# Rebalanced side-projection filler in the RWKV tile loop, and batched one-hot construction with GpSimd gating in the dense-gate build

A Trainium2 kernel in raw Bass, reviewed for correctness before it was run.

## The reference

~~~python
import jax, jax.numpy as jnp
from jax import lax
import numpy as np
D_MODEL = 2048
BATCH = 1
SEQ = 512
DEPTH = 1
MLSTM_HEADS = 4
MLSTM_DK = 256
MLSTM_DV = 256
MLSTM_CONV = 4
MLSTM_CHUNK = 64
RWKV_HEADS = 16
RWKV_HEAD = 64
RWKV_WIDTH = RWKV_HEADS * RWKV_HEAD
W_LORA = 96
A_LORA = 96
G_LORA = 256
PEER_HEADS = 8
N_KEYS = 128
N_EXPERTS = N_KEYS * N_KEYS
PEER_TOPK = 16
D_KEY = 256
EXPERT_BLOCK = 128
RMS_EPS = 1e-6
GN_EPS = 64e-5
L2_EPS = 1e-12
MLSTM_QK = MLSTM_HEADS * MLSTM_DK
MLSTM_V = MLSTM_HEADS * MLSTM_DV
MLSTM_COLS = 2 * MLSTM_QK + 2 * MLSTM_V + 2 * MLSTM_HEADS
RWKV_COLS = 3 * RWKV_WIDTH + W_LORA + A_LORA + G_LORA
GATE_COLS = 2 * D_MODEL
D_IN = MLSTM_COLS + RWKV_COLS + GATE_COLS
kernel_name = "hybrid_mlstm_rwkv7_peer_block"
def rms_norm(x, gain):
    xf = x.astype(jnp.float32)
    y = xf * lax.rsqrt(jnp.mean(xf * xf, axis=-1, keepdims=True) + RMS_EPS)
    return (y * gain.astype(jnp.float32)).astype(x.dtype)
def split_columns(p, sizes):
    offsets = np.cumsum(np.array(sizes))[:-1].tolist()
    return jnp.split(p, offsets, axis=-1)
def token_shift(p):
    return jnp.pad(p, ((0, 0), (1, 0), (0, 0)))[:, :-1]
def causal_depthwise_conv(p, w):
    K, C = w.shape
    return lax.conv_general_dilated(
        p, w[:, None, :].astype(p.dtype), window_strides=(1,), padding=[(K - 1, 0)],
        dimension_numbers=('NWC', 'WIO', 'NWC'), feature_group_count=C)
def mlstm_chunkwise(q, k, v, ig, lf):
    B, H, T, DK = q.shape
    DV = v.shape[-1]
    L = MLSTM_CHUNK
    NC = T // L
    q = q * DK ** -0.5
    causal = jnp.tril(jnp.ones((L, L), dtype=bool))
    def chunks(t):
        return jnp.moveaxis(t.reshape(B, H, NC, L, *t.shape[3:]), 2, 0)
    def step(carry, xs):
        C, n, m = carry
        qc, kc, vc, igc, lfc = xs
        b = jnp.cumsum(lfc, axis=-1)
        dmat = b[..., :, None] - b[..., None, :] + igc[..., None, :]
        dmat = jnp.where(causal, dmat, -jnp.inf)
        inter = b + m[..., None]
        m_t = jnp.maximum(inter, jnp.max(dmat, axis=-1))
        s = jnp.einsum('bhtd,bhsd->bhts', qc, kc) * jnp.exp(dmat - m_t[..., None])
        w_inter = jnp.exp(inter - m_t)
        num = (jnp.einsum('bhts,bhsv->bhtv', s, vc)
               + w_inter[..., None] * jnp.einsum('bhtd,bhdv->bhtv', qc, C))
        den = jnp.sum(s, axis=-1) + w_inter * jnp.einsum('bhtd,bhd->bht', qc, n)
        h = num / jnp.maximum(jnp.abs(den), jnp.exp(-m_t))[..., None]
        g_end = b[..., -1:] - b + igc
        m_new = jnp.maximum(b[..., -1] + m, jnp.max(g_end, axis=-1))
        decay = jnp.exp(b[..., -1] + m - m_new)
        ws = jnp.exp(g_end - m_new[..., None])
        C_new = decay[..., None, None] * C + jnp.einsum('bhsd,bhsv->bhdv', kc * ws[..., None], vc)
        n_new = decay[..., None] * n + jnp.einsum('bhsd,bhs->bhd', kc, ws)
        return (C_new, n_new, m_new), h
    init = (jnp.zeros((B, H, DK, DV), jnp.float32),
            jnp.zeros((B, H, DK), jnp.float32),
            jnp.zeros((B, H), jnp.float32))
    _, h = lax.scan(step, init, tuple(chunks(t) for t in (q, k, v, ig, lf)))
    return jnp.moveaxis(h, 0, 2).reshape(B, H, T, DV)
def mlstm_branch(p, conv_w, b_i, b_f):
    B, T, _ = p.shape
    qk, v, o, i_pre, f_pre = split_columns(p, (2 * MLSTM_QK, MLSTM_V, MLSTM_V, MLSTM_HEADS, MLSTM_HEADS))
    qk = jax.nn.silu(causal_depthwise_conv(qk, conv_w))
    q, k = jnp.split(qk, 2, axis=-1)
    def heads(t):
        return t.reshape(B, T, MLSTM_HEADS, -1).transpose(0, 2, 1, 3).astype(jnp.float32)
    ig = (i_pre + b_i).astype(jnp.float32).transpose(0, 2, 1)
    lf = jax.nn.log_sigmoid((f_pre + b_f).astype(jnp.float32)).transpose(0, 2, 1)
    h = mlstm_chunkwise(heads(q), heads(k), heads(v), ig, lf)
    h = h.transpose(0, 2, 1, 3).reshape(B, T, MLSTM_V).astype(p.dtype)
    return jax.nn.sigmoid(o) * h
def wkv7_scan(r, decay, k, v, aa, bb):
    B, T, H, N = r.shape
    xs = tuple(jnp.moveaxis(t, 1, 0) for t in (r, decay, k, v, aa, bb))
    def step(S, inp):
        r_t, w_t, k_t, v_t, a_t, b_t = inp
        sa = jnp.einsum('bhvk,bhk->bhv', S, a_t)
        S = (S * w_t[:, :, None, :] + sa[..., None] * b_t[:, :, None, :]
             + v_t[..., None] * k_t[:, :, None, :])
        return S, jnp.einsum('bhvk,bhk->bhv', S, r_t)
    _, y = lax.scan(step, jnp.zeros((B, H, N, N), jnp.float32), xs)
    return jnp.moveaxis(y, 0, 1)
def rwkv7_branch(p, mu, w0, w2, a0, a2, g2, k_k, k_a, r_k, ln_w, ln_b):
    B, T, _ = p.shape
    p = p + (token_shift(p) - p) * mu
    r, k, v, wl, al, gl = split_columns(p, (RWKV_WIDTH, RWKV_WIDTH, RWKV_WIDTH, W_LORA, A_LORA, G_LORA))
    w = -jax.nn.softplus(-(w0 + jnp.tanh(wl) @ w2).astype(jnp.float32)) - 0.5
    decay = jnp.exp(-jnp.exp(w))
    a = jax.nn.sigmoid((a0 + al @ a2).astype(jnp.float32))
    g = jax.nn.sigmoid(gl) @ g2
    def heads(t):
        return t.astype(jnp.float32).reshape(B, T, RWKV_HEADS, RWKV_HEAD)
    kk = heads(k * k_k)
    kk = kk / jnp.maximum(jnp.sqrt(jnp.sum(kk * kk, axis=-1, keepdims=True)), L2_EPS)
    k = k.astype(jnp.float32) * (1.0 + (a - 1.0) * k_a)
    rh, kh, vh = heads(r), heads(k), heads(v)
    y = wkv7_scan(rh, heads(decay), kh, vh, -kk, kk * heads(a))
    mean = jnp.mean(y, axis=-1, keepdims=True)
    var = jnp.mean(jnp.square(y - mean), axis=-1, keepdims=True)
    y = ((y - mean) * lax.rsqrt(var + GN_EPS)).reshape(B, T, RWKV_WIDTH)
    y = y * ln_w.astype(jnp.float32) + ln_b.astype(jnp.float32)
    bonus = jnp.sum(rh * kh * r_k.astype(jnp.float32), axis=-1, keepdims=True) * vh
    y = y + bonus.reshape(B, T, RWKV_WIDTH)
    return y.astype(p.dtype) * g
def peer_ffn(xn, w_query, sub_keys, expert_u, expert_v):
    B, T, D = xn.shape
    NT = B * T
    xt = xn.reshape(NT, D)
    q = (xt @ w_query).reshape(NT, PEER_HEADS, 2, D_KEY // 2).astype(jnp.float32)
    s = jnp.einsum('nhpd,pkd->nhpk', q, sub_keys.astype(jnp.float32))
    v1, i1 = lax.top_k(s[:, :, 0], PEER_TOPK)
    v2, i2 = lax.top_k(s[:, :, 1], PEER_TOPK)
    cand = (v1[..., :, None] + v2[..., None, :]).reshape(NT, PEER_HEADS, PEER_TOPK * PEER_TOPK)
    best, ci = lax.top_k(cand, PEER_TOPK)
    e1 = jnp.take_along_axis(i1, ci // PEER_TOPK, axis=-1)
    e2 = jnp.take_along_axis(i2, ci % PEER_TOPK, axis=-1)
    idx = e1 * N_KEYS + e2
    gate = jax.nn.softmax(best, axis=-1)
    NB = NT // EXPERT_BLOCK
    HK = PEER_HEADS * PEER_TOPK
    xb = xt.reshape(NB, EXPERT_BLOCK, D)
    ib = idx.reshape(NB, EXPERT_BLOCK, HK)
    gb = gate.reshape(NB, EXPERT_BLOCK, HK)
    def block(args):
        xc, ic, gc = args
        act = jax.nn.gelu(jnp.einsum('cd,ced->ce', xc, expert_u[ic]), approximate=False)
        return jnp.einsum('ce,ced->cd', (gc * act).astype(xc.dtype), expert_v[ic])
    return lax.map(block, (xb, ib, gb)).reshape(B, T, D)
def setup_inputs(seed: int = 0) -> dict:
    key = jax.random.key(seed)
    ks = jax.random.split(key, 32)
    L = DEPTH
    def nrm(k, shape, scale):
        return jax.random.normal(k, shape, jnp.float32) * scale
    return {
        "x": nrm(ks[0], (BATCH, SEQ, D_MODEL), 1.0),
        "norm_mix_gain": 1.0 + nrm(ks[1], (L, D_MODEL), 0.05),
        "w_in": nrm(ks[2], (L, D_MODEL, D_IN), D_MODEL ** -0.5),
        "mlstm_conv": nrm(ks[3], (L, MLSTM_CONV, 2 * MLSTM_QK), MLSTM_CONV ** -0.5),
        "mlstm_b_i": nrm(ks[4], (L, MLSTM_HEADS), 0.1),
        "mlstm_b_f": jnp.linspace(3.0, 6.0, MLSTM_HEADS, dtype=jnp.float32)[None] + nrm(ks[5], (L, MLSTM_HEADS), 0.1),
        "rwkv_mu": jax.random.uniform(ks[6], (L, RWKV_COLS), jnp.float32),
        "rwkv_w0": nrm(ks[7], (L, RWKV_WIDTH), 0.5),
        "rwkv_w2": nrm(ks[8], (L, W_LORA, RWKV_WIDTH), W_LORA ** -0.5),
        "rwkv_a0": nrm(ks[9], (L, RWKV_WIDTH), 0.1),
        "rwkv_a2": nrm(ks[10], (L, A_LORA, RWKV_WIDTH), A_LORA ** -0.5),
        "rwkv_g2": nrm(ks[11], (L, G_LORA, RWKV_WIDTH), G_LORA ** -0.5),
        "rwkv_k_k": 0.85 + nrm(ks[12], (L, RWKV_WIDTH), 0.1),
        "rwkv_k_a": 1.0 + nrm(ks[13], (L, RWKV_WIDTH), 0.1),
        "rwkv_r_k": nrm(ks[14], (L, RWKV_HEADS, RWKV_HEAD), 0.1),
        "rwkv_ln_w": 1.0 + nrm(ks[15], (L, RWKV_WIDTH), 0.05),
        "rwkv_ln_b": nrm(ks[16], (L, RWKV_WIDTH), 0.01),
        "proj_mlstm": nrm(ks[17], (L, MLSTM_V, D_MODEL), MLSTM_V ** -0.5),
        "proj_rwkv": nrm(ks[18], (L, RWKV_WIDTH, D_MODEL), RWKV_WIDTH ** -0.5),
        "w_out": nrm(ks[19], (L, D_MODEL, D_MODEL), D_MODEL ** -0.5),
        "norm_ffn_gain": 1.0 + nrm(ks[20], (L, D_MODEL), 0.05),
        "peer_w_query": nrm(ks[21], (L, D_MODEL, PEER_HEADS * D_KEY), D_MODEL ** -0.5),
        "peer_sub_keys": nrm(ks[22], (L, 2, N_KEYS, D_KEY // 2), (D_KEY // 2) ** -0.5),
        "peer_u": nrm(ks[23], (L, N_EXPERTS, D_MODEL), D_MODEL ** -0.5),
        "peer_v": nrm(ks[24], (L, N_EXPERTS, D_MODEL), 0.5 * PEER_HEADS ** -0.5),
        "norm_final_gain": 1.0 + nrm(ks[25], (D_MODEL,), 0.05),
    }
def reference(x, norm_mix_gain, w_in, mlstm_conv, mlstm_b_i, mlstm_b_f, rwkv_mu, rwkv_w0, rwkv_w2,
              rwkv_a0, rwkv_a2, rwkv_g2, rwkv_k_k, rwkv_k_a, rwkv_r_k, rwkv_ln_w, rwkv_ln_b,
              proj_mlstm, proj_rwkv, w_out, norm_ffn_gain, peer_w_query, peer_sub_keys,
              peer_u, peer_v, norm_final_gain):
    h = x
    for l in range(DEPTH):
        xn = rms_norm(h, norm_mix_gain[l])
        p = xn @ w_in[l]
        p_m, p_r, p_g = split_columns(p, (MLSTM_COLS, RWKV_COLS, GATE_COLS))
        y_m = mlstm_branch(p_m, mlstm_conv[l], mlstm_b_i[l], mlstm_b_f[l])
        y_r = rwkv7_branch(p_r, rwkv_mu[l], rwkv_w0[l], rwkv_w2[l], rwkv_a0[l], rwkv_a2[l],
                           rwkv_g2[l], rwkv_k_k[l], rwkv_k_a[l], rwkv_r_k[l], rwkv_ln_w[l], rwkv_ln_b[l])
        g_m, g_r = jnp.split(jax.nn.sigmoid(p_g), 2, axis=-1)
        mixed = g_m * (y_m @ proj_mlstm[l]) + g_r * (y_r @ proj_rwkv[l])
        h = h + mixed @ w_out[l]
        h = h + peer_ffn(rms_norm(h, norm_ffn_gain[l]), peer_w_query[l], peer_sub_keys[l],
                         peer_u[l], peer_v[l])
    return rms_norm(h, norm_final_gain)
_drawn_inputs = setup_inputs
def setup_inputs(seed=0):
    import zlib
    import numpy as np
    out = dict(_drawn_inputs(seed))
    spreads = {}
    factors = {'mlstm_b_i': 8.0,
     'rwkv_a0': 3.249,
     'rwkv_k_k': 5.373,
     'rwkv_ln_w': 3.296,
     'rwkv_ln_b': 8.0,
     'norm_ffn_gain': 2.74}
    for name, (base, spread) in spreads.items():
        noise = np.random.default_rng([zlib.crc32(name.encode()), seed]).standard_normal(out[name].shape)
        drawn = base * np.exp(spread * noise) if base else spread * noise
        out[name] = __import__('jax').numpy.asarray(drawn.astype(out[name].dtype))
    for name, factor in factors.items():
        out[name] = (out[name] * factor).astype(out[name].dtype)
    return out
~~~

## The kernel before

This version passed the check below.

Parts that the change does not touch are left out, as marked.

~~~python
from contextlib import ExitStack
import concourse.bass as bass
from concourse import mybir
from concourse.alu_op_type import AluOpType as ALU
F32 = mybir.dt.float32
F32R = mybir.dt.float32r
BF16 = mybir.dt.bfloat16
U32 = mybir.dt.uint32
ACT = mybir.ActivationFunctionType
AX = mybir.AxisListType
P = 128
T = 512
TT = T // P
D = 2048
KT = D // P
CH = 64
NCH = T // CH
RJ = 1024 // P
MH = 4
HEADS, TOPK, NKEYS = 8, 16, 128
DECAY = float(2.718281828459045 ** -0.5)
RMS_EPS, GN_EPS, L2_EPS = 1e-6, 64e-5, 1e-12
LEVELS = [1, 2, 4, 8, 16, 32]
N_LORA = 4
N_SIDE = 4
U_RWKV = N_LORA
U_MLSTM = U_RWKV + (4 + N_SIDE) * RJ
U_MIX = U_MLSTM + 6 * MH
U_OUT = U_MIX + KT
U_QUERY = U_OUT + KT
GROUPS = NKEYS // 2
AHEAD = HEADS + 4
U_TAIL = U_QUERY + 4 * HEADS
N_TAIL = 6
U_PEER = U_TAIL + 2 * (AHEAD - HEADS)
U_SCORED = U_PEER + 2 * (AHEAD - 1)
N_UNITS = U_PEER + 2 * GROUPS + 2 * (GROUPS - AHEAD)
F_TR, F_INTRA, F_X0, F_LEVEL, F_W, F_G, F_U, F_S = 2, 2, 2, 4, 2, 2, 3, 2
C_RP, N_RP = 0, 10
C_LMU = C_RP + RJ * N_RP
C_BI = C_LMU + N_LORA
C_CONV = C_BI + 2
C_GAIN = C_CONV + 16 * 4
N_PAR = C_GAIN + 3 * KT
class Steps:
    def __init__(self, eng, sem):
        self.eng, self.sem, self.base, self.n = eng, sem, 0, 0
# ... lines 48 to 54 left out
    def leave(self, times):
        base, n, per = self.kept
        assert self.n == per, f"steps in the loop's body: {self.n}"
        self.base, self.n = base, n + per * times
def own(eng, ins, sem, value):
    ins.then_inc(sem, 1)
    eng.wait_ge(sem, value)
def build(nc, stream, lora_w, params, x_t, keys_t, out_t):
    dram = lambda name, shape: nc.dram_tensor(name, shape, F32, kind="Internal").ap()
# ... lines 64 to 69 left out
    GB = 16
    GT = T // GB
    gate_d = dram("gates_scratch", (GB, P, NKEYS, GT))
    ctx = ExitStack()
    with ctx:
        stack = [ctx]
        sb = lambda name, shape, dt=F32: stack[-1].enter_context(nc.sbuf_tensor(name, shape, dt))
        sem = lambda name: ctx.enter_context(nc.semaphore(name))
        ps = ctx.enter_context(nc.psum_tensor("ps", [P, 8, 512], F32))
# ... lines 79 to 104 left out
        AR = sb("AR", [P, 2, T]); Bt = sb("Bt", [P, T]); Kt = sb("Kt", [P, T])
        Vn = sb("Vn", [P, TT, P]); Bn = sb("Bn", [P, TT, P]); Kn = sb("Kn", [P, TT, P]); An = sb("An", [P, TT, P])
        WT = sb("WT", [P, T]); Gn = sb("Gn", [P, 2, TT, CH]); Un = sb("Un", [P, TT, 2, CH])
# ... lines 108 to 116 left out
        X = over[:, 8:10, :].rearrange("p n (a t) -> p (n a) t", a=4)
        XT = over[:, 10:12, :].rearrange("p n (a t) -> p (n a) t", a=4)
        Z = over[:, 12:14, :].rearrange("p n (a t) -> p (n a) t", a=4)
        Mb = over[:, 14:16, :].rearrange("p n (a t) -> p (n a) t", a=4)
        AKVf = over[:, 12:14, :].rearrange("p n t -> p (n t)")
        AKV = AKVf[:, 0:T].rearrange("p (h n c) -> p h n c", h=2, n=TT)
# ... lines 123 to 128 left out
        QK = sb("QK", [P, 4, T])
        Dm = sb("Dm", [P, TT, T])
        Vm = sb("Vm", [P, TT, 256])
        SD = sb("SD", [P, TT, T])
# ... lines 133 to 143 left out
        H = sb("H", [P, KT, T])
# ... lines 145 to 151 left out
        EGT = sb("EGT", [P, 3, T])
        stack.append(ExitStack())
        EG = sb("EG", [P, 3, TT, P])
        keys = sb("keys", [P, 2, P])
        qsb = sb("qsb", [P, 2, T])
        ssb = sb("ssb", [P, 2, TT, P]); srep = sb("srep", [P, P])
        v16 = sb("v16", [P, 2, TT, TOPK]); i16 = sb("i16", [P, 2, TT, TOPK], U32); if16 = sb("if16", [P, 2, TT, TOPK])
        cand = sb("cand", [P, 256]); crep = sb("crep", [P, 256])
        best = sb("best", [P, TT, TOPK]); ci = sb("ci", [P, TT, TOPK], U32)
        chi = sb("chi", [P, 2, TT, TOPK], U32); chf = sb("chf", [P, 2, TT, TOPK])
        eq = sb("eq", [P, TOPK, TOPK])
        ex = sb("ex", [P, TT, TOPK]); sm = sb("sm", [P, 2, TT])
        subphase()
        OH = 16
        POOL_OH = 7
        oh2 = sb("oh2", [P, OH, P]); oh1 = sb("oh1", [P, OH, P]); key2 = sb("key2", [P, 16])
        stage = [sb(f"stage{s}", [P, NKEYS, GT]) for s in range(2)]
        stack.pop().close()
        subphase()
        gt = sb("gt", [P, 2, 2, T]); act_ = sb("act_", [P, 2, 2, T])
        gah = [sb(f"gah{s}", [P, 2, T], F32R) for s in range(2)]
        gal = [sb(f"gal{s}", [P, 2, T], F32R) for s in range(2)]
        sq3 = sb("sq3", [P, 2, T]); sum3 = sb("sum3", [P, T]); rstd3 = sb("rstd3", [P, T])
        stack.pop().close()
        stack.pop().close()
# ... lines 177 to 179 left out
        consts = sem("consts")
        passed = sem("passed")
        pool_step, dve_step, act_step = sem("pool_step"), sem("dve_step"), sem("act_step")
        sq_ready, sq_used, sq_summed, sum_ready, var_sum = (sem(n) for n in ("sq_ready", "sq_used", "sq_summed", "sum_ready", "var_sum"))
# ... lines 184 to 203 left out
        den_ready, hm_ready, ym_ready, ym_stored, og_in, og_used = sem("den_ready"), sem("hm_ready"), sem("ym_ready"), sem("ym_stored"), sem("og_in"), sem("og_used")
        yr_in, yrh_ready, yrl_ready = [sem("yr_in0"), sem("yr_in1")], sem("yrh_ready"), sem("yrl_ready")
        ym_in, ymh_ready, yml_ready = [sem(f"ym_in{h}") for h in range(MH - 1)], sem("ymh_ready"), sem("yml_ready")
        sg_in, mix_ready = [sem("sg_in0"), sem("sg_in1")], sem("mix_ready")
        mh_ready, ml_ready, h_in, h_ready = sem("mh_ready"), sem("ml_ready"), sem("h_in"), sem("h_ready")
        pre_ready, pre_in = sem("pre_ready"), [sem("pre_in0"), sem("pre_in1")]
        pre_stored = [sem("pre_stored0"), sem("pre_stored1")]
        q_saved, key_scores, ssb_saved, sel_done = sem("q_saved"), sem("key_scores"), sem("ssb_saved"), sem("sel_done")
        best_ready, ex_ready, routed, egt_ready, egt_saved = sem("best_ready"), sem("ex_ready"), sem("routed"), sem("egt_ready"), sem("egt_saved")
        oh1_ready, key2_ready, oh2p_ready, oh2d_ready, dense_saved, oh_used = sem("oh1_ready"), sem("key2_ready"), sem("oh2p_ready"), sem("oh2d_ready"), sem("dense_saved"), sem("oh_used")
        gates_stored = [sem("gates_stored0"), sem("gates_stored1")]
        gt_in, gelu_ready, ga_ready, gah_ready, gal_ready = [sem("gt_in0"), sem("gt_in1")], sem("gelu_ready"), sem("ga_ready"), sem("gah_ready"), sem("gal_ready")
        out_ready, out_added, last_ready, out_stored = sem("out_ready"), sem("out_added"), sem("last_ready"), sem("out_stored")
        rp = lambda j, c: par[:, bass.ds(j * N_RP + c, 1)]
        def load_unit(sp, n, s, first=False):
            if not first:
                sp.wait_ge(w_lo, n - 1)
            sp.dma_start(raw[s][:, :], stream[bass.ds(n, 1)].rearrange("a p n -> p (a n)")).then_inc(w_loaded[s], 16)
        def split_hi(act, n, s, first=False):
            act.wait_ge(w_loaded[s], 8 * n + 16 - 8 * s)
            if not first:
                act.wait_ge(w_used, n - 1)
            act.activation(wh[s][:, :], raw[s][:, :], ACT.Copy).then_inc(w_hi, 1)
# ... lines 227 to 229 left out
        def products(pe, dst, s, k, n, h, l, kx, start, stop):
# ... lines 231 to 233 left out
            return pe.matmul(dst, w_l, h[:, kx, :], start=False, stop=stop)
        def unit(pe, n, s, dst, k0=0, k1=KT):
            if k0 == 0:
                pe.wait_ge(w_lo, n + 1)
# ... lines 238 to 241 left out
        class Filler:
            def __init__(self, pe, n, units, waits):
                self.pe, self.n, self.units, self.at, self.waits = pe, n, units, 0, waits
            def __call__(self, m):
                for _ in range(m):
                    c, k = divmod(self.at, KT)
                    if c < self.units:
                        if k == 0:
                            self.waits(c)
                        unit(self.pe, self.n + c, c % 2, bank(6 + c % 2), k, k + 1)
                        self.at += 1
# ... lines 253 to 264 left out
        def _(sp):
# ... lines 266 to 273 left out
            def load_lora(j):
                sp.dma_start(lw[:, :, :], lora_w[bass.ds(j, 1)].rearrange("a p c n -> p (a c) n")).then_inc(lw_in, 16)
            for c in range(4):
                load_unit(sp, U_RWKV + c, c % 2)
# ... lines 278 to 299 left out
            def load_merge(d, dd):
                for c in range(2):
                    sp.dma_start(sgm[:, dd, c, :], sg_d[bass.ds(2 * d + dd + KT * c, 1)].rearrange("a p t -> p (a t)")).then_inc(sg_in[dd], 16)
            for dd in range(2):
                load_unit(sp, U_MIX + dd, dd)
# ... lines 305 to 333 left out
        def _(pool):
# ... lines 335 to 389 left out
                    split_lo(pool, U_MLSTM + 4 + 2 * h + c, c)
            for n in range(2):
                for c in range(4 * n, 4 * n + 4):
                    pool.wait_ge(yrh_ready, c + 1)
                    pool.tensor_tensor(yl_r[:, c, :], yrraw[c % 2][:, :], yh_r[:, c, :].bitcast(F32), ALU.subtract).then_inc(yrl_ready, 1)
                split_lo(pool, U_MIX + n, n)
            with pool.Fori(0, (U_TAIL + N_TAIL - U_MIX) // 2) as h:
                for c in range(2):
                    split_lo(pool, U_MIX + 2 + 2 * h + c, c)
            def onehots(i, first=False):
                if not first:
                    pool.wait_ge(oh2p_ready, POOL_OH * i)
                own(pool, pool.tensor_copy(key2[:, :], EGT[:, 1, bass.ds(16 * i, 16)]), key2_ready, i + 1)
                for u in range(1, 2 * POOL_OH, 2):
                    if not first:
                        pool.wait_ge(oh_used, 16 * i + u - OH + 1)
                        pool.sem_inc(passed, 1)
                    pool.tensor_scalar(oh2[:, u, :], iota128[:, :], key2[:, u:u + 1], None, ALU.is_equal).then_inc(oh2p_ready, 1)
            pool.wait_ge(egt_saved, 3)
            onehots(0, first=True)
            with pool.Fori(1, T // 16) as i:
                onehots(i)
            with pool.Fori(0, (N_UNITS - U_TAIL - N_TAIL - 2) // 2) as h:
                for c in range(2):
                    split_lo(pool, U_TAIL + N_TAIL + 2 + 2 * h + c, c)
        @block.scalar
        def _(act):
            step = Steps(act, act_step)
            st = {"norms": 0}
            def square(Hs, sq, k):
                act.activation(sq[:, k % 2, :], Hs[:, k, :], ACT.Square).then_inc(sq_ready, 1)
            def norm_act(nt):
                m = st["norms"]; st["norms"] += 1
                act.wait_ge(var_ready, m + 1)
                act.activation(rstd_of(m), rstd_of(m), ACT.Sqrt).then_inc(std_ready, 1)
                if nt is not None:
                    for k in range(KT):
                        act.wait_ge(nt_ready, m * KT + k + 1)
                        act.activation(xh[:, k, :], nt[:, k % 2, :], ACT.Copy).then_inc(nh_ready, 1)
            rstd_of = lambda m: (rstd1, rstd2, rstd3)[m][:, :]
            for k in range(KT):
                act.wait_ge(x_in[k // 4], 16)
# ... lines 432 to 464 left out
            def act_o(j, saved, stored):
                act_side(tile_unit(j, 3), 1, og_d[bass.ds(j, 1)], saved, stored)
            def act_gate(j, c, n, last=0):
                stored = 2 * j + c // 2
                act_side(n, c % 2, sg_d[bass.ds(4 * j + c, 1)], 5 * j + 3 - last + c,
                         stored + j + 2 - last if c % 2 else stored)
            def act_prep(j, a):
# ... lines 472 to 475 left out
                act.wait_ge(cs_ready, j + 1)
                act.activation(E1, cs, ACT.Exp, scale=-DECAY)
                act.activation(E2, cs, ACT.Exp, scale=DECAY)
                act.activation(E0, E0, ACT.Exp, scale=-DECAY).then_inc(exps_ready, 1)
                a(0)
                act.wait_ge(kksum_ready, j + 1)
                act.activation(t1, bank(3), ACT.Sqrt).then_inc(kknorm_ready, 1)
                a(1)
            def act_b(j, follow):
                act.wait_ge(tr_ready, 4 * j + 2)
                act.activation(Vn[:, :, :].rearrange("p a b -> p (a b)"), bank(0), ACT.Copy).then_inc(tr_savedA, 1)
                act.activation(Bn[:, :, :].rearrange("p a b -> p (a b)"), bank(1), ACT.Copy).then_inc(tr_savedA, 1)
                follow(F_TR + 4 * F_INTRA)
                for q in range(2):
                    act.wait_ge(x0_ready, 2 * j + q + 1)
                    act.activation(X[:, 4 * q:4 * q + 4, :], bank(q), ACT.Copy).then_inc(x0_saved, 1)
                follow(F_X0)
                for n in range(1, len(LEVELS)):
                    follow(F_LEVEL)
                    if n < len(LEVELS) - 1:
                        for q in range(2):
                            act.wait_ge(xx_ready, 2 * (4 * j + n - 1) + q + 1)
                            act.activation(X[:, 4 * q:4 * q + 4, :], bank(2 + q), ACT.Copy).then_inc(x_saved, 1)
                    follow(F_LEVEL)
                act.wait_ge(wt_ready, j + 1)
                act.activation(WT[:, :], bank(0), ACT.Copy).then_inc(wt_saved, 1)
                follow(F_W)
                act.wait_ge(g_ready, j + 1)
                act.activation(Gn[:, :, :, :], ps[:, 2:4, :].rearrange("p b (n c) -> p b n c", n=TT)[:, :, :, 0:CH], ACT.Copy).then_inc(g_saved, 1)
                follow(F_G)
                for c in range(NCH):
                    follow(F_U)
                    follow(F_S)
                act.wait_ge(s_saved, NCH * j + NCH)
                act.wait_ge(y_ready, j + 1)
                act.activation(ysb[:, :], bank(0), ACT.Copy).then_inc(y_saved, 1)
                act.wait_ge(yvar_ready, j + 1)
                act.activation(ysq[:, :], bank(5), ACT.Sqrt, scale=1.0 / CH, bias=cst[:, 1:2]).then_inc(ystd_ready, 1)
                act.wait_ge(yo_ready, j + 1)
                act.dma_start(yr_d[bass.ds(j, 1)].rearrange("a p t -> p (a t)"), ysb[:, :]).then_inc(yr_stored, 16)
            for s in range(2):
                act.sem_inc(sg_stored[s], 16)
            for c in range(3):
                act_a(0, c, first=True)
            act_o(0, 1, 0)
            with act.Fori(1, RJ) as i:
                def save(c):
                    if c == 0:
                        act_a(i, 2)
                    elif c == 1:
                        act_o(i, 5 * i - 3, 3 * i - 2)
                    else:
                        act_gate(i - 1, c - 2, tile_unit(i, c + 2))
                act_prep(i - 1, lambda c: act_a(i, c))
                act_b(i - 1, Follower(6, save))
                act.wait_ge(yr_stored, 16 * (i - 1) + 16)
# ... lines 532 to 561 left out
            def silu(h, c):
                act.wait_ge(conv_ready, 4 * h + c + 1)
                act.activation(QK[:, c, :], cacc[:, c % 2, :], ACT.Silu).then_inc(qk_ready, 1)
            def save_v(h, first=False, between=None):
                n = U_MLSTM + 6 * h
                act.wait_ge(w_used, n + 5)
# ... lines 568 to 589 left out
            def act_att_store(h):
                act.wait_ge(ym_ready, h + 1)
                act.dma_start(ym_d[bass.ds(2 * h, 2)].rearrange("a p t -> p a t"), ymo[:, :, :]).then_inc(ym_stored, 16)
            def load_og(h):
                act.dma_start(og[:, :, :], og_d[bass.ds(2 * h, 2)].rearrange("a p t -> p a t")).then_inc(og_in, 16)
            for c in range(2):
                save_pc(0, c, first=True)
# ... lines 597 to 625 left out
            def act_mix(d, dd):
                split_hi(act, U_MIX + 2 * d + dd + 2, dd)
                act.wait_ge(mix_ready, 2 * d + dd + 1)
                act.activation(xh[:, bass.ds(2 * d + dd, 1), :].rearrange("p a t -> p (a t)"), mxo[:, dd, :], ACT.Copy).then_inc(mh_ready, 1)
            with act.Fori(0, KT // 2) as d:
                for dd in range(2):
# ... lines 632 to 641 left out
            def act_ahead(e, s, n):
                act.wait_ge(w_used, n + 1)
                act.wait_ge(pre_stored[s], 8 * e + 16 - 8 * s)
                own(act, act.activation(preb[:, s, :], bank(4 + s), ACT.Gelu), pre_ready, e + 1)
                act.dma_start(act_d[bass.ds(e, 1)].rearrange("a p t -> p (a t)"), preb[:, s, :]).then_inc(pre_stored[s], 16)
                split_hi(act, n + 2, s)
            def act_route(h, first=False):
# ... lines 649 to 674 left out
            for m in range(3):
                act.wait_ge(egt_ready, m + 1)
                act.activation(EGT[:, m, :], bank(4 + m), ACT.Copy).then_inc(egt_saved, 1)
            def act_dense(b, s, first=False):
                if not first:
                    act.wait_ge(gates_stored[s], 8 * b - 8 * s)
                with act.Fori(0, GT // 16) as q:
                    for c in range(4):
                        act.wait_ge(oh_used, GT * b + 16 * q + 4 * c + 4)
                        act.activation(stage[s][:, :, bass.ds(16 * q + 4 * c, 4)].rearrange("p e t -> p t e"),
                                       bank(c).rearrange("p (t e) -> p t e", t=4), ACT.Copy).then_inc(dense_saved, 1)
                act.wait_ge(dense_saved, (GT // 4) * (b + 1))
                act.dma_start(gate_d[bass.ds(b, 1)].rearrange("a p e t -> p (a e t)"),
                              stage[s][:, :, :].rearrange("p e t -> p (e t)")).then_inc(gates_stored[s], 16)
# ... lines 689 to 695 left out
            def load_group(g, s, ahead):
                for e in range(2):
                    act.dma_start(gt[:, s, e, :].rearrange("p (b t) -> p b t", b=GB),
                                  gate_d[:, :, bass.ds(2 * g + e, 1), :].rearrange("b p a t -> p b (a t)")).then_inc(gt_in[s], 16)
                if ahead:
                    act.dma_start(act_[:, s, :, :], act_d[bass.ds(2 * g, 2)].rearrange("a p t -> p a t")).then_inc(pre_in[s], 16)
            def act_halves(g, s):
                for e in range(2):
# ... lines 704 to 751 left out
        def _(dve):
# ... lines 753 to 905 left out
            SC = [(2, 0), (3, 0), (4, 0), (3, 384)]
# ... lines 907 to 991 left out
            with dve.Fori(0, HEADS) as h:
# ... lines 993 to 999 left out
                for tt in range(TT):
                    c3 = lambda t: t[:, :].rearrange("p (a b) -> p a b", a=TOPK)
                    step(dve.tensor_tensor(c3(cand), v16[:, 0, tt, :].unsqueeze(2).to_broadcast([P, TOPK, TOPK]),
                                           v16[:, 1, tt, :].unsqueeze(1).to_broadcast([P, TOPK, TOPK]), ALU.add))
                    top16(best[:, tt, :], ci[:, tt, :], cand[:, :], crep[:, :])
                dve.tensor_tensor(ex[:, :, :], best[:, :, :], best[:, :, 0:1].to_broadcast([P, TT, TOPK]), ALU.subtract).then_inc(best_ready, 1)
                step(dve.tensor_scalar(chi[:, 0, :, :], ci[:, :, :], 4, None, ALU.logical_shift_right))
                step(dve.tensor_scalar(chi[:, 1, :, :], ci[:, :, :], 15, None, ALU.bitwise_and))
                step(dve.tensor_copy(chf[:, :, :, :], chi[:, :, :, :]))
                for tt in range(TT):
                    for c in range(2):
                        step(dve.tensor_tensor(eq[:, :, :], chf[:, c, tt, :].unsqueeze(2).to_broadcast([P, TOPK, TOPK]),
                                               iota16[:, :].unsqueeze(1).to_broadcast([P, TOPK, TOPK]), ALU.is_equal))
                        step(dve.tensor_tensor(eq[:, :, :], eq[:, :, :], if16[:, c, tt, :].unsqueeze(1).to_broadcast([P, TOPK, TOPK]), ALU.mult))
                        step(dve.tensor_reduce(EG[:, c, tt, bass.ds(TOPK * h, TOPK)], eq[:, :, :], AX.X, ALU.add))
                dve.wait_ge(ex_ready, h + 1)
                step(dve.tensor_reduce(sm[:, 0, :], ex[:, :, :], AX.X, ALU.add))
                step(dve.reciprocal(sm[:, 1, :], sm[:, 0, :]))
                dve.tensor_tensor(EG[:, 2, :, bass.ds(TOPK * h, TOPK)], ex[:, :, :], sm[:, 1, :].unsqueeze(2).to_broadcast([P, TT, TOPK]),
                                  ALU.mult).then_inc(routed, 1)
                dve.wait_ge(routed, h + 1)
                step.leave(HEADS)
            dve.wait_ge(egt_saved, 3)
            def onehots(i, first=False):
                for u in range(OH):
                    t = lambda m: EGT[:, m, bass.ds(16 * i + u, 1)]
                    if u % 8 == 0:
                        if not first:
                            dve.wait_ge(oh_used, 16 * i + u + 7 - OH)
                        even = slice(u, u + 8, 2)
                        keys4 = EGT[:, 1, bass.ds(16 * i + u, 8)].rearrange("p (a b) -> p a b", b=2)[:, :, 0:1]
                        dve.tensor_tensor(oh2[:, even, :], iota128[:, :].unsqueeze(1).to_broadcast([P, 4, P]),
                                          keys4.to_broadcast([P, 4, P]), ALU.is_equal).then_inc(oh2d_ready, 1)
                    if not first:
                        dve.wait_ge(oh_used, 16 * i + u - OH + 1)
                    if u > 2 * POOL_OH:
                        dve.tensor_scalar(oh2[:, u, :], iota128[:, :], t(1), None, ALU.is_equal)
                    dve.tensor_scalar(oh1[:, u, :], iota128[:, :], t(0), t(2), ALU.is_equal, ALU.mult).then_inc(oh1_ready, 1)
            onehots(0, first=True)
            with dve.Fori(1, T // OH) as i:
                onehots(i)
            def dve_gated(g, s, ahead):
                dve.wait_ge(gt_in[s], 16 * (g - s) + 32)
                if ahead:
                    dve.wait_ge(pre_in[s], 8 * (g - s) + 16)
                for e in range(2):
                    if not ahead:
                        dve.wait_ge(gelu_ready, 2 * (g - AHEAD) + e + 1)
                    dve.tensor_tensor(act_[:, s, e, :], act_[:, s, e, :], gt[:, s, e, :], ALU.mult).then_inc(ga_ready, 1)
                for e in range(2):
                    dve.wait_ge(gah_ready, 2 * g + e + 1)
                    dve.tensor_tensor(gal[s][:, e, :], act_[:, s, e, :], gah[s][:, e, :].bitcast(F32), ALU.subtract).then_inc(gal_ready, 1)
            def dve_values(g, n0, behind=None):
                for d in range(KT):
                    if d % 8 == 7:
# ... lines 1055 to 1090 left out
        def _(pe):
# ... lines 1092 to 1110 left out
            for n in range(2, N_LORA):
                pe.wait_ge(lora_p, n - 1)
                unit(pe, n, n % 2, bank(6 + n % 2))
            def unit_waits(i, c):
                if isinstance(i, int) and i == 0:
                    pe.wait_ge(lora_p, 3 + c) if c < 2 else pe.wait_ge(pin_saved, c - 1)
                elif c < 2:
                    pe.wait_ge(side_saved, 5 * i - 4)
                elif c < 5:
                    pe.wait_ge(pin_saved, 3 * i + c - 1)
                else:
                    pe.wait_ge(side_saved, 5 * i - 8 + c)
            def pe_prep(j, n, waits):
                pe.wait_ge(lw_in, 16 * j + 16)
                pe.wait_ge(lora_ready, N_LORA)
                pe.matmul(bank(0), lw[:, 0, :], lora[:, 0, :], start=True, stop=True).then_inc(lw_mm, 1)
                pe.matmul(bank(1), lw[:, 1, :], lora[:, 1, :], start=True, stop=True).then_inc(lw_mm, 1)
                pe.matmul(bank(2), lw[:, 2, :], lora[:, 2, :], start=True, stop=False)
                pe.matmul(bank(2), lw[:, 3, :], lora[:, 3, :], start=False, stop=True).then_inc(lw_mm, 1)
                waits(0)
                unit(pe, n, 0, bank(6))
                pe.wait_ge(kk_ready, j + 1)
                pe.matmul(bank(3), headones[:, :], t2, start=True, stop=True).then_inc(kksum_ready, 1)
                waits(1)
                unit(pe, n + 1, 1, bank(7), 0, KT // 2)
                pe.wait_ge(bprod_ready, j + 1)
                pe.matmul(bank(4), headones[:, :], t2, start=True, stop=True).then_inc(bsum_ready, 1)
                unit(pe, n + 1, 1, bank(7), KT // 2, KT)
            def pe_b(j, fill):
                pe.wait_ge(prep_done, j + 1)
                for n, (src, dst) in enumerate(((v_, 0), (Bt[:, :], 1), (Kt[:, :], 2), (AR[:, 0, :], 3))):
                    for tt in range(TT):
                        last = pe.transpose(bank(dst)[:, tt * P:tt * P + P], src[:, tt * P:tt * P + P], ident[:, :])
                    last.then_inc(tr_ready, 1)
                fill(F_TR)
                hs = [slice(CH * h, CH * h + CH) for h in range(2)]
                for m in range(8):
                    h, tt = divmod(m, TT)
                    t = slice(P * tt, P * tt + P)
                    if m >= 2:
                        pe.wait_ge(intra_saved, 8 * j + m - 1)
# ... lines 1152 to 1155 left out
                    if m % 2:
                        fill(F_INTRA)
                pe.wait_ge(xt0_ready, j + 1)
                pe.wait_ge(tr_savedA, 2 * j + 2)
                for m in range(8):
                    last = pe.transpose(bank(m // 4)[:, (m % 4) * P:(m % 4) * P + P], XT[:, m, :], ident[:, :])
                    if m % 4 == 3:
                        last.then_inc(x0_ready, 1)
                fill(F_X0)
                pe.wait_ge(tr_savedD, 2 * j + 2)
                pe.wait_ge(intra_saved, 8 * j + 8)
                part = lambda b, m: bank(b + m // 4)[:, (m % 4) * P:(m % 4) * P + P]
                for n in range(1, len(LEVELS)):
                    lv = 5 * j + n - 1
                    pe.wait_ge(mb_ready, lv + 1)
                    if n == 1:
                        pe.wait_ge(x0_saved, 2 * j + 2)
                    else:
                        pe.wait_ge(x_saved, 2 * (4 * j + n - 1))
                    for m in range(8):
                        last = pe.matmul(part(0, m), Mb[:, m, :], X[:, m, :], start=True, stop=True)
                        if m % 4 == 3:
                            last.then_inc(z_ready, 1)
                    fill(F_LEVEL)
                    pe.wait_ge(z_saved, 2 * lv + 2)
                    if n > 1:
                        pe.wait_ge(xt_saved, 2 * lv)
                    if n < len(LEVELS) - 1:
                        for m in range(8):
                            last = pe.matmul(part(2, m), XT[:, m, :], Z[:, m, :], start=True, stop=True)
                            if m % 4 == 3:
                                last.then_inc(xx_ready, 1)
                    for m in range(8):
                        last = pe.matmul(part(4, m), Z[:, m, :], XT[:, m, :], start=True, stop=True)
                        if m % 4 == 3:
                            last.then_inc(xt_ready, 1)
                    fill(F_LEVEL)
                pe.wait_ge(xt_saved, 2 * (5 * j + 5))
                for m in range(8):
                    h, tt = divmod(m, TT)
                    last = pe.matmul(bank(0)[hs[h], P * tt:P * tt + P], An[:, tt, hs[h]], XT[:, m, :], start=True, stop=True)
                last.then_inc(wt_ready, 1)
                for m in range(8):
                    h, tt = divmod(m, TT)
                    last = pe.matmul(part(4, m), M4[:, m, 2, :], Vn[:, tt, :], start=True, stop=True)
                last.then_inc(akv_ready, 1)
                fill(F_W)
                pe.wait_ge(akv_saved, 2 * j + 2)
                for m in range(8):
                    h, tt = divmod(m, TT)
                    last = pe.matmul(part(2, m), XT[:, m, :], AKVf[:, CH * m:CH * m + P], start=True, stop=True)
                last.then_inc(g_ready, 1)
                fill(F_G)
                pe.wait_ge(wt_saved, j + 1)
                pe.wait_ge(g_saved, j + 1)
                for c in range(NCH):
                    tt, q = divmod(c, 2)
                    pe.matmul(bank(3)[hs[q], 0:P], WT[:, CH * c:CH * c + CH], Sh[:, c, :], start=True, stop=True).then_inc(u_ready, 1)
                    fill(F_U)
                    pe.wait_ge(u_saved, NCH * j + c + 1)
                    pe.matmul(bank(4)[:, 0:P], Kn[hs[q], tt, :], Vn[hs[q], tt, :], start=True, stop=False)
                    pe.matmul(bank(4)[:, 0:P], Bn[hs[q], tt, :], Un[hs[q], tt, :, :].rearrange("p h c -> p (h c)"),
                              start=False, stop=True).then_inc(s_ready, 1)
                    fill(F_S)
                    pe.wait_ge(s_saved, NCH * j + c + 1)
                for c in range(NCH):
                    pe.matmul(bank(0)[:, CH * c:CH * c + CH], Sh[:, c, :], AR[:, 1, CH * c:CH * c + CH],
                              start=c == 0, stop=False, skip_group_check=True)
                for h in range(2):
                    for tt in range(TT):
                        dst = bank(0)[hs[h], P * tt:P * tt + P]
                        pe.matmul(dst, Un[:, tt, h, :], M4[:, TT * h + tt, 1, :], start=False, stop=False, skip_group_check=True)
                        last = pe.matmul(dst, Vn[:, tt, hs[h]], M4[:, TT * h + tt, 3, :], start=False, stop=True, skip_group_check=True)
                last.then_inc(y_ready, 1)
                pe.wait_ge(y_saved, j + 1)
                pe.matmul(bank(1), headones[:, :], ysb[:, :], start=True, stop=True).then_inc(mean_ready, 1)
                pe.wait_ge(ysq_ready, j + 1)
                pe.matmul(bank(5), headones[:, :], ysq[:, :], start=True, stop=True).then_inc(yvar_ready, 1)
            for c in range(4):
                unit_waits(0, c)
                unit(pe, tile_unit(0, c), c % 2, bank(6 + c % 2))
            pe.wait_ge(consts, 2)
            with pe.Fori(1, RJ) as i:
                pe_prep(i - 1, tile_unit(i, 0), lambda c: unit_waits(i, c))
                pe_b(i - 1, Filler(pe, tile_unit(i, 2), 6, lambda c: unit_waits(i, 2 + c)))
            last_waits = lambda c: pe.wait_ge(side_saved, 5 * RJ - 4 + max(c - 1, 0))
            pe_prep(RJ - 1, U_MLSTM - N_SIDE, last_waits)
            pe_b(RJ - 1, Filler(pe, U_MLSTM - 2, N_SIDE, lambda c: last_waits(c + 2)))
            def pe_gate_rows():
                pe.wait_ge(rows_ready, 1)
# ... lines 1246 to 1273 left out
            SC = [(2, 0), (3, 0), (4, 0), (3, 384)]
# ... lines 1275 to 1354 left out
            with pe.Fori(1, HEADS) as h:
                for c in range(2):
                    unit(pe, U_QUERY + 4 * h + c, c, bank(c))
                for c in range(2):
                    pe.wait_ge(ssb_saved, 2 * h + c - 1)
# ... lines 1360 to 1364 left out
            pe.wait_ge(pre_ready, 2 * HEADS + N_TAIL)
            for m in range(3):
                for tt in range(TT):
                    last = pe.transpose(bank(4 + m)[:, P * tt:P * tt + P], EG[:, m, tt, :], ident[:, :])
                last.then_inc(egt_ready, 1)
            def dense(i, first=False):
                for c in range(4):
                    if not first:
                        pe.wait_ge(dense_saved, 4 * i + c - 3)
                    for u in range(4):
                        n = 4 * c + u
                        if n % 2 == 0:
                            pe.wait_ge(oh2d_ready, 2 * i + n // 8 + 1)
                        elif n < 2 * POOL_OH:
                            pe.wait_ge(oh2p_ready, POOL_OH * i + n // 2 + 1)
                        pe.wait_ge(oh1_ready, 16 * i + 4 * c + u + 1)
                        last = pe.matmul(bank(c)[:, P * u:P * u + P], oh2[:, 4 * c + u, :], oh1[:, 4 * c + u, :], start=True, stop=True)
                        last.then_inc(oh_used, 1)
            dense(0, first=True)
            with pe.Fori(1, T // 16) as i:
                dense(i)
            def pe_scores(g, n0, first=False):
                for e in range(2):
                    if not first:
                        pe.wait_ge(gelu_ready, 2 * (g - AHEAD) + e - 1)
                    unit(pe, n0 + e, e, bank(e))
            def pe_values(g, s, n0, first=False):
                pe.wait_ge(gal_ready, 2 * g + 2)
                for half in range(2):
                    pe.wait_ge(w_lo, n0 + half + 1)
                    for dd in range(8):
                        d = 8 * half + dd
                        if not (first and d < 4):
                            pe.wait_ge(out_added, KT * g + d - 3)
                        for e in range(2):
# ... lines 1400 to 1405 left out
            for e in range(N_TAIL, N_TAIL + 2):
                ahead(2 * HEADS + e, e % 2, U_TAIL + e)
            pe.wait_ge(dense_saved, T // 4)
            pe.wait_ge(pre_ready, 2 * AHEAD)
            pe_values(0, 0, U_PEER, first=True)
# ... lines 1411 to 1424 left out
STEPS_RWKV, STEPS_MLSTM, STEPS_ROUTE = 38, 21, 93
_INS = ["stream", "lora_w", "params", "x_t", "keys_t"]
def layout(i):
# ... lines 1428 to 1432 left out
    RB = 4 * 1024 + 2 * MH
    GBASE = RB + 3 * 1024 + 96 + 96 + 256
# ... lines 1435 to 1484 left out
def kernel(**inputs):
# ... lines 1486 to 1490 left out
    args = [nc.dram_tensor(k, arrays[k].shape, F32, kind="ExternalInput").ap() for k in _INS]
    out = nc.dram_tensor("out", (KT, P, T), F32, kind="ExternalOutput").ap()
# ... lines 1493 to 1497 left out
~~~

## The change

The RWKV tile loop slices the next tile's projection matmuls into the gaps of the recurrence. This version redistributes those slices, adding filler before `prep_done` and after the mean matmul, and starting the second projection unit before `kk_ready`. In the expert-gate build, the Vector engine makes four rows of both one-hot tables per instruction, GpSimd multiplies the first table by the gates in place, and TensorE waits on one semaphore per four rows. The aim is fewer instructions and less TensorE idle time with the same arithmetic.

~~~diff
--- before.py
+++ after.py
@@ -34,9 +34,9 @@
 N_TAIL = 6
 U_PEER = U_TAIL + 2 * (AHEAD - HEADS)
 U_SCORED = U_PEER + 2 * (AHEAD - 1)
 N_UNITS = U_PEER + 2 * GROUPS + 2 * (GROUPS - AHEAD)
-F_TR, F_INTRA, F_X0, F_LEVEL, F_W, F_G, F_U, F_S = 2, 2, 2, 4, 2, 2, 3, 2
+F_PREP, F_TR, F_INTRA, F_X0, F_Z, F_X, F_W, F_G, F_U, F_S, F_Y = 3, 2, 2, 2, 4, 3, 2, 2, 3, 2, 2
 C_RP, N_RP = 0, 10
 C_LMU = C_RP + RJ * N_RP
 C_BI = C_LMU + N_LORA
 C_CONV = C_BI + 2
@@ -162,10 +162,9 @@
         eq = sb("eq", [P, TOPK, TOPK])
         ex = sb("ex", [P, TT, TOPK]); sm = sb("sm", [P, 2, TT])
         subphase()
         OH = 16
-        POOL_OH = 7
-        oh2 = sb("oh2", [P, OH, P]); oh1 = sb("oh1", [P, OH, P]); key2 = sb("key2", [P, 16])
+        oh2 = sb("oh2", [P, OH, P]); oh1 = sb("oh1", [P, OH, P])
         stage = [sb(f"stage{s}", [P, NKEYS, GT]) for s in range(2)]
         stack.pop().close()
         subphase()
         gt = sb("gt", [P, 2, 2, T]); act_ = sb("act_", [P, 2, 2, T])
@@ -209,9 +208,9 @@
         pre_ready, pre_in = sem("pre_ready"), [sem("pre_in0"), sem("pre_in1")]
         pre_stored = [sem("pre_stored0"), sem("pre_stored1")]
         q_saved, key_scores, ssb_saved, sel_done = sem("q_saved"), sem("key_scores"), sem("ssb_saved"), sem("sel_done")
         best_ready, ex_ready, routed, egt_ready, egt_saved = sem("best_ready"), sem("ex_ready"), sem("routed"), sem("egt_ready"), sem("egt_saved")
-        oh1_ready, key2_ready, oh2p_ready, oh2d_ready, dense_saved, oh_used = sem("oh1_ready"), sem("key2_ready"), sem("oh2p_ready"), sem("oh2d_ready"), sem("dense_saved"), sem("oh_used")
+        oh_ready, gated_ready, dense_saved, oh_used = sem("oh_ready"), sem("gated_ready"), sem("dense_saved"), sem("oh_used")
         gates_stored = [sem("gates_stored0"), sem("gates_stored1")]
         gt_in, gelu_ready, ga_ready, gah_ready, gal_ready = [sem("gt_in0"), sem("gt_in1")], sem("gelu_ready"), sem("ga_ready"), sem("gah_ready"), sem("gal_ready")
         out_ready, out_added, last_ready, out_stored = sem("out_ready"), sem("out_added"), sem("last_ready"), sem("out_stored")
         rp = lambda j, c: par[:, bass.ds(j * N_RP + c, 1)]
@@ -395,21 +394,17 @@
                 split_lo(pool, U_MIX + n, n)
             with pool.Fori(0, (U_TAIL + N_TAIL - U_MIX) // 2) as h:
                 for c in range(2):
                     split_lo(pool, U_MIX + 2 + 2 * h + c, c)
-            def onehots(i, first=False):
-                if not first:
-                    pool.wait_ge(oh2p_ready, POOL_OH * i)
-                own(pool, pool.tensor_copy(key2[:, :], EGT[:, 1, bass.ds(16 * i, 16)]), key2_ready, i + 1)
-                for u in range(1, 2 * POOL_OH, 2):
-                    if not first:
-                        pool.wait_ge(oh_used, 16 * i + u - OH + 1)
-                        pool.sem_inc(passed, 1)
-                    pool.tensor_scalar(oh2[:, u, :], iota128[:, :], key2[:, u:u + 1], None, ALU.is_equal).then_inc(oh2p_ready, 1)
+            def gated(i):
+                for c in range(OH // 4):
+                    pool.wait_ge(oh_ready, OH // 4 * i + c + 1)
+                    pool.tensor_tensor(oh1[:, 4 * c:4 * c + 4, :], oh1[:, 4 * c:4 * c + 4, :],
+                                       EGT[:, 2, bass.ds(OH * i + 4 * c, 4)].unsqueeze(2).to_broadcast([P, 4, P]),
+                                       ALU.mult).then_inc(gated_ready, 1)
             pool.wait_ge(egt_saved, 3)
-            onehots(0, first=True)
-            with pool.Fori(1, T // 16) as i:
-                onehots(i)
+            with pool.Fori(0, T // OH) as i:
+                gated(i)
             with pool.Fori(0, (N_UNITS - U_TAIL - N_TAIL - 2) // 2) as h:
                 for c in range(2):
                     split_lo(pool, U_TAIL + N_TAIL + 2 + 2 * h + c, c)
         @block.scalar
@@ -481,8 +476,9 @@
                 act.wait_ge(kksum_ready, j + 1)
                 act.activation(t1, bank(3), ACT.Sqrt).then_inc(kknorm_ready, 1)
                 a(1)
             def act_b(j, follow):
+                follow(F_PREP)
                 act.wait_ge(tr_ready, 4 * j + 2)
                 act.activation(Vn[:, :, :].rearrange("p a b -> p (a b)"), bank(0), ACT.Copy).then_inc(tr_savedA, 1)
                 act.activation(Bn[:, :, :].rearrange("p a b -> p (a b)"), bank(1), ACT.Copy).then_inc(tr_savedA, 1)
                 follow(F_TR + 4 * F_INTRA)
@@ -490,14 +486,14 @@
                     act.wait_ge(x0_ready, 2 * j + q + 1)
                     act.activation(X[:, 4 * q:4 * q + 4, :], bank(q), ACT.Copy).then_inc(x0_saved, 1)
                 follow(F_X0)
                 for n in range(1, len(LEVELS)):
-                    follow(F_LEVEL)
+                    follow(F_Z)
                     if n < len(LEVELS) - 1:
                         for q in range(2):
                             act.wait_ge(xx_ready, 2 * (4 * j + n - 1) + q + 1)
                             act.activation(X[:, 4 * q:4 * q + 4, :], bank(2 + q), ACT.Copy).then_inc(x_saved, 1)
-                    follow(F_LEVEL)
+                    follow(F_X)
                 act.wait_ge(wt_ready, j + 1)
                 act.activation(WT[:, :], bank(0), ACT.Copy).then_inc(wt_saved, 1)
                 follow(F_W)
                 act.wait_ge(g_ready, j + 1)
@@ -508,8 +504,9 @@
                     follow(F_S)
                 act.wait_ge(s_saved, NCH * j + NCH)
                 act.wait_ge(y_ready, j + 1)
                 act.activation(ysb[:, :], bank(0), ACT.Copy).then_inc(y_saved, 1)
+                follow(F_Y)
                 act.wait_ge(yvar_ready, j + 1)
                 act.activation(ysq[:, :], bank(5), ACT.Sqrt, scale=1.0 / CH, bias=cst[:, 1:2]).then_inc(ystd_ready, 1)
                 act.wait_ge(yo_ready, j + 1)
                 act.dma_start(yr_d[bass.ds(j, 1)].rearrange("a p t -> p (a t)"), ysb[:, :]).then_inc(yr_stored, 16)
@@ -1020,22 +1017,16 @@
                 dve.wait_ge(routed, h + 1)
                 step.leave(HEADS)
             dve.wait_ge(egt_saved, 3)
             def onehots(i, first=False):
-                for u in range(OH):
-                    t = lambda m: EGT[:, m, bass.ds(16 * i + u, 1)]
-                    if u % 8 == 0:
-                        if not first:
-                            dve.wait_ge(oh_used, 16 * i + u + 7 - OH)
-                        even = slice(u, u + 8, 2)
-                        keys4 = EGT[:, 1, bass.ds(16 * i + u, 8)].rearrange("p (a b) -> p a b", b=2)[:, :, 0:1]
-                        dve.tensor_tensor(oh2[:, even, :], iota128[:, :].unsqueeze(1).to_broadcast([P, 4, P]),
-                                          keys4.to_broadcast([P, 4, P]), ALU.is_equal).then_inc(oh2d_ready, 1)
+                for c in range(OH // 4):
                     if not first:
-                        dve.wait_ge(oh_used, 16 * i + u - OH + 1)
-                    if u > 2 * POOL_OH:
-                        dve.tensor_scalar(oh2[:, u, :], iota128[:, :], t(1), None, ALU.is_equal)
-                    dve.tensor_scalar(oh1[:, u, :], iota128[:, :], t(0), t(2), ALU.is_equal, ALU.mult).then_inc(oh1_ready, 1)
+                        dve.wait_ge(oh_used, OH * i + 4 * c + 4 - OH)
+                    for m, rows_of in ((1, oh2), (0, oh1)):
+                        last = dve.tensor_tensor(rows_of[:, 4 * c:4 * c + 4, :], iota128[:, :].unsqueeze(1).to_broadcast([P, 4, P]),
+                                                 EGT[:, m, bass.ds(OH * i + 4 * c, 4)].unsqueeze(2).to_broadcast([P, 4, P]),
+                                                 ALU.is_equal)
+                    last.then_inc(oh_ready, 1)
             onehots(0, first=True)
             with dve.Fori(1, T // OH) as i:
                 onehots(i)
             def dve_gated(g, s, ahead):
@@ -1128,16 +1119,18 @@
                 pe.matmul(bank(2), lw[:, 2, :], lora[:, 2, :], start=True, stop=False)
                 pe.matmul(bank(2), lw[:, 3, :], lora[:, 3, :], start=False, stop=True).then_inc(lw_mm, 1)
                 waits(0)
                 unit(pe, n, 0, bank(6))
+                waits(1)
+                unit(pe, n + 1, 1, bank(7), 0, 7)
                 pe.wait_ge(kk_ready, j + 1)
                 pe.matmul(bank(3), headones[:, :], t2, start=True, stop=True).then_inc(kksum_ready, 1)
-                waits(1)
-                unit(pe, n + 1, 1, bank(7), 0, KT // 2)
+                unit(pe, n + 1, 1, bank(7), 7, 12)
                 pe.wait_ge(bprod_ready, j + 1)
                 pe.matmul(bank(4), headones[:, :], t2, start=True, stop=True).then_inc(bsum_ready, 1)
-                unit(pe, n + 1, 1, bank(7), KT // 2, KT)
+                unit(pe, n + 1, 1, bank(7), 12, KT)
             def pe_b(j, fill):
+                fill(F_PREP)
                 pe.wait_ge(prep_done, j + 1)
                 for n, (src, dst) in enumerate(((v_, 0), (Bt[:, :], 1), (Kt[:, :], 2), (AR[:, 0, :], 3))):
                     for tt in range(TT):
                         last = pe.transpose(bank(dst)[:, tt * P:tt * P + P], src[:, tt * P:tt * P + P], ident[:, :])
@@ -1175,9 +1168,9 @@
                     for m in range(8):
                         last = pe.matmul(part(0, m), Mb[:, m, :], X[:, m, :], start=True, stop=True)
                         if m % 4 == 3:
                             last.then_inc(z_ready, 1)
-                    fill(F_LEVEL)
+                    fill(F_Z)
                     pe.wait_ge(z_saved, 2 * lv + 2)
                     if n > 1:
                         pe.wait_ge(xt_saved, 2 * lv)
                     if n < len(LEVELS) - 1:
@@ -1188,9 +1181,9 @@
                     for m in range(8):
                         last = pe.matmul(part(4, m), Z[:, m, :], XT[:, m, :], start=True, stop=True)
                         if m % 4 == 3:
                             last.then_inc(xt_ready, 1)
-                    fill(F_LEVEL)
+                    fill(F_X)
                 pe.wait_ge(xt_saved, 2 * (5 * j + 5))
                 for m in range(8):
                     h, tt = divmod(m, TT)
                     last = pe.matmul(bank(0)[hs[h], P * tt:P * tt + P], An[:, tt, hs[h]], XT[:, m, :], start=True, stop=True)
@@ -1228,8 +1221,9 @@
                         last = pe.matmul(dst, Vn[:, tt, hs[h]], M4[:, TT * h + tt, 3, :], start=False, stop=True, skip_group_check=True)
                 last.then_inc(y_ready, 1)
                 pe.wait_ge(y_saved, j + 1)
                 pe.matmul(bank(1), headones[:, :], ysb[:, :], start=True, stop=True).then_inc(mean_ready, 1)
+                fill(F_Y)
                 pe.wait_ge(ysq_ready, j + 1)
                 pe.matmul(bank(5), headones[:, :], ysq[:, :], start=True, stop=True).then_inc(yvar_ready, 1)
             for c in range(4):
                 unit_waits(0, c)
@@ -1370,15 +1364,10 @@
             def dense(i, first=False):
                 for c in range(4):
                     if not first:
                         pe.wait_ge(dense_saved, 4 * i + c - 3)
+                    pe.wait_ge(gated_ready, 4 * i + c + 1)
                     for u in range(4):
-                        n = 4 * c + u
-                        if n % 2 == 0:
-                            pe.wait_ge(oh2d_ready, 2 * i + n // 8 + 1)
-                        elif n < 2 * POOL_OH:
-                            pe.wait_ge(oh2p_ready, POOL_OH * i + n // 2 + 1)
-                        pe.wait_ge(oh1_ready, 16 * i + 4 * c + u + 1)
                         last = pe.matmul(bank(c)[:, P * u:P * u + P], oh2[:, 4 * c + u, :], oh1[:, 4 * c + u, :], start=True, stop=True)
                         last.then_inc(oh_used, 1)
             dense(0, first=True)
             with pe.Fori(1, T // 16) as i:
~~~

## The check

The check is the build for the chip, then a run in the instruction-level simulator with its race detector on. The run must end, and the outputs must be finite and agree with the reference within bounds. The ways it can end:

A. it passes
B. a data race: two accesses to the same memory (SBUF, PSUM or DRAM) that nothing orders, a PSUM bank conflict among them
C. a semaphore race: a wait that different increments can meet, or an increment or clear that is not ordered with a wait and can change what the wait sees
D. deadlock or hang: instructions wait on each other for ever, whether the build finds the cycle, the simulator stops, or the run times out
E. NaN or inf turns up in an output or on the way
F. wrong values: finite, but they differ from the reference by more than the check allows
G. a read of memory that was never written or still holds another tile's data, or an access out of bounds
H. the build refuses the kernel: no space, an operand or instruction that the hardware rules do not allow, or a check of the builder such as low-precision accumulation
I. the chip stops the program with an error

## The review, before the run

**Filler totals.** A tile's filler must supply 6 units × 16 slices = 96.
- Old: 2+4·2+2+5·(4+4)+2+2+8·(3+2) = 96.
- New: 3+2+8+2+5·(4+3)+2+2+40+2 = 96.

`Filler` and `Follower` receive the same constants in the same order on TensorE and ScalarE. The last tile needs only 64 slices, reached at chunk c=1, so `F_Y` adds nothing there.

**Unit boundaries, slice by slice.**
- The count is 15 after X0. Units then end inside level 1 `F_Z` (16), level 3 `F_Z` (32), level 5 `F_X` (48), the end of c=1 `F_S` (64), c=5 `F_U` (80) and `F_Y` (96).
- `fill(F_PREP)` opens unit 2, which needs `pin_saved >= 3i+1`. ScalarE supplies that in `a(0)`, after a unit TensorE has already finished.
- Unit 3 now opens in level 1 `F_Z`. It needs `3i+2`, supplied by `a(1)` inside `act_prep`.
- Unit 4 opens in level 3 `F_Z` and needs `save(0)`, which was due at level 1.
- Units 5 to 7 need `side_saved` 5i-3, 5i-2 and 5i-1. Those come from saves two units earlier.

No fill waits on a save that ScalarE places after a TensorE step still to come.

**`F_Y`.** ScalarE raises `y_saved`, then runs `save(5)`. TensorE issues the mean matmul and its last two slices before `pe.wait_ge(ysq_ready, j + 1)`. Neither engine waits on the other's later step.

**`pe_prep`.** Unit n+1 is cut 0–7, 7–12 and 12–16, which is complete. `waits(1)` asks the same `side_saved` value as `waits(0)`. The high half of its weights was split in the previous iteration, or before the loop when i=1. The extra filler uses only banks 6 and 7, while preparation uses 0–4 and the normalisation 0, 1 and 5.

**Least trusted place.** GpSimd's `split_lo` order inside the RWKV loop is not shown. A deadlock would need a low-half split placed behind GpSimd work that depends on a step now falling after the fill. Those steps are transposes, level results, `s_saved` and `y_saved`. The Trainium skill's PSUM page says GpSimd cannot access PSUM, so it cannot do these evacuations itself. The moves are otherwise small, so this is unlikely.

**One-hot buffers.**
- The Vector engine writes `oh2`, then `oh1`, for four rows, and increments `oh_ready` on the second. The old code relied on the same in-order completion for `oh2` row 15.
- GpSimd waits `OH // 4 * i + c + 1`, multiplies the `oh1` rows in place and increments `gated_ready`.
- TensorE waits `4 * i + c + 1`. This covers `oh2` through the chain Vector → GpSimd → TensorE. The existing `w_hi`/`w_lo` scheme already uses such a chain for `wh`.
- Reuse: `dve.wait_ge(oh_used, OH * i + 4 * c + 4 - OH)` gives 4 at i=1, c=0, exactly the four matmuls of the previous use. Those matmuls followed the GpSimd multiply, so the Vector rewrite is ordered after it too.
- Counts over 32 trips: 128 `oh_ready`, 128 `gated_ready` and 512 `oh_used`. All waits stay within these. `dense_saved` is untouched.

**Memory.** Removing `key2` moves `stage` down 64 bytes. Then `gt`, `act_`, `gah` and `gal` together overlay `EGT`, `oh2`, `oh1` and part of `stage[0]`. Those later writes come after the dense matmuls and gate stores. Writes over routing tiles still follow `egt_saved >= 3`.

**Shapes and numerics.** `EGT[:, m, bass.ds(...)]` is [P, 4]; `unsqueeze(2).to_broadcast([P, 4, P])` matches idioms already used. Index 0 feeds `oh1`, index 1 feeds `oh2`, index 2 is the gate. Equality gives exact 0 or 1, and the fp32 product is unchanged.

**Dropped `passed` increment.** It followed GpSimd waits before `tensor_scalar`. Other visible GpSimd code waits and then issues `tensor_tensor` directly, so the new form has precedent.

Chances: A 88%, B 3%, C 1%, D 4%, E 0.5%, F 1%, G 0.5%, H 1.5%, I 0.5%.
Forecast: A.

## The result

The version passed the check.

## Why

The old version passed and so did the new one, so only the moved or rewritten parts need explaining. No run with a part left out is shown; every "would" below is not run.

**Filler budget.** A loop trip must supply 6 units of 16 slices, which is 96. The new constants give 3+2+8+2+35+2+2+40+2 = 96, and the old ones also gave 96. TensorE's `fill` and ScalarE's `follow` use the same names in the same order. Dropping `F_Y` on TensorE alone would stop it at 94, leaving the last unit two slices short when ScalarE comes to save it.

**Place of `F_Y`.** In code order ScalarE raises `y_saved` and only then reaches `follow(F_Y)`, where the sixth unit is saved. TensorE waits `pe.wait_ge(y_saved, j + 1)`, issues the mean matmul, then `fill(F_Y)`, then waits for `ysq_ready`. ScalarE therefore holds nothing that TensorE needs to finish those slices. With `follow(F_Y)` placed above the `ysb` copy, ScalarE would wait for slices that TensorE issues only after `y_saved`: a cycle.

**Banks 6 and 7.** In trip i the side saves bring `side_saved` to 5i-3 through 5i+1, the last being unit 7 in bank 7. In the next trip both `waits(0)` and `waits(1)` ask for 5(i+1)-4 = 5i+1. Starting the second unit before `kk_ready` thus cannot overwrite bank 7 early. The cuts 0–7, 7–12 and 12–16 cover all sixteen slices. The fill before `prep_done` opens unit 2, which waits for `pin_saved` to reach 3i+1; `a(0)` in `act_prep` handles the unit concerned, and TensorE has already issued that unit.

**One-hot chain.** Three engines now touch `oh1`.
- The Vector engine writes four rows of `oh2`, then of `oh1`, and increments `oh_ready` on the second instruction.
- GpSimd waits `OH // 4 * i + c + 1`, which is 4i+c+1, multiplies in place and increments `gated_ready`.
- TensorE waits `pe.wait_ge(gated_ready, 4 * i + c + 1)`.
- The Vector engine rewrites the rows after `OH * i + 4 * c + 4 - OH`, which is 4 at i=1, c=0: all four matmuls of the previous use.

Those matmuls waited for the GpSimd multiply, so the rewrite is also ordered after that multiply. Over 32 trips there are 128, 128 and 512 increments, and no wait exceeds them. Keeping the old single-row bound, `16 * i + u - OH + 1` with u = 4c, would have waited for one matmul of the four. The Vector engine could then overwrite three rows still being read. Waiting on `oh_ready` in TensorE would have let it read ungated rows, racing with the multiply.

**Values.** Index 1 of `EGT` feeds `oh2`, index 0 feeds `oh1` and index 2 is the gate, as before. The comparison gives 0 or 1, so the product equals the old fused one. GpSimd still waits `egt_saved` 3 before its first multiply.

**Memory.** `oh2`, `oh1` and `stage[0]` take 8, 8 and 16 KiB per partition. The last sub-phase starts where `EGT` did, 6 KiB below `oh2`, so in declaration order `gt`, `act_`, `gah` and `gal` fill `EGT`, `oh2`, `oh1` and the first 10 KiB of `stage[0]`; `sq3` and `sum3` fall on the rest of `stage[0]`, and `rstd3` falls on `stage[1]`. In code order the loads and writes shown there follow the dense stage, whose gates pass through `dense_saved` and `gates_stored`; no final wait on `gates_stored` is among the lines shown.

**Not settled.** The bodies of `Follower` and `act_side`, GpSimd's split order in the RWKV loop and the purpose of the dropped `passed` increment cannot be read from the lines shown. That the change is sound in these places, and that the increment was not needed, rests on the pass. Any gain in time is not shown.

## On a chip

The `oh2` write carries no increment of its own: it relies on the following `oh1` instruction completing after it, which follows the code's earlier practice but is not shown on a chip. The Trainium skill's SBUF page also says that a Vector instruction with two SBUF inputs contends with a GpSimd instruction that reads SBUF, so the batched comparisons and the gating multiplies may block each other; this concerns time, and no chip run is shown.

## The review in hindsight

The forecast was right. The deciding steps were the slice count of 96 on both engines, with each unit boundary placed, and the chain Vector to GpSimd to TensorE checked at its first reuse: "exactly the four matmuls of the previous use". The review also saw that the reuse wait covers GpSimd's in-place multiply, although that wait names only TensorE's progress.

It named GpSimd's `split_lo` order as the least trusted place and said why the lines shown could not close it. The pass shows that this order does not deadlock under the new filler.

One small gap remains. The memory paragraph follows the overlay only as far as `stage[0]`. The sizes put `sq3` and `sum3` on the rest of `stage[0]` and `rstd3` on `stage[1]`, which also moved down when `key2` went, and the review does not mention them. That did not affect the forecast.

## What to carry to other kernels

When filler work is moved between the steps of two engines, sum the slices per trip on both sides and place each unit's end. Then check that the save of a unit never stands before an increment which the filling engine needs first.

When several rows are batched under one semaphore, the reuse wait must cover every reader of the whole batch. When an engine is put in the middle of a chain, the consumer must be ordered after that engine, directly or through a chain of waits, and the writer's reuse must be ordered after both.
